# A change to a kernel

A Trainium2 kernel in raw Bass. Each change is traced through the code before it is run; then its result is given, and at the end why.

## The inputs

From the reference program:

~~~python
D_MODEL = 1024
BATCH = 1
SEQ = 512
DEPTH = 2
PLE_DIM = 256
D_FF = 2816
LN_EPS = 1e-5
RMS_EPS = 1e-6
DEEPNORM_ALPHA = (2 * DEPTH) ** 0.25
DEEPNORM_BETA = (8 * DEPTH) ** -0.25
GDN_HEADS = 8
GDN_DK = 64
GDN_DV = 64
GDN_CONV = 4
GDN_CHUNK = 64
SB_HEADS = 4
SB_DIM = 64
MLA_HEADS = 4
MLA_NOPE = 64
MLA_ROPE = 32
MLA_V = 64
MLA_Q_RANK = 256
MLA_KV_RANK = 128
ROPE_BASE = 10000.0
Q_BLOCK = 128
MIX_WIDTH = GDN_HEADS * GDN_DV + SB_HEADS * SB_DIM + MLA_HEADS * MLA_V
IN_WIDTHS = (
    GDN_HEADS * GDN_DK, GDN_HEADS * GDN_DK, GDN_HEADS * GDN_DV,
    GDN_HEADS * GDN_DV,
    GDN_HEADS, GDN_HEADS,
    SB_HEADS * SB_DIM, SB_HEADS * SB_DIM, SB_HEADS * SB_DIM,
    MLA_Q_RANK,
    MLA_KV_RANK + MLA_ROPE,
)
IN_TOTAL = int(sum(IN_WIDTHS))
IN_SPLITS = tuple(int(s) for s in np.cumsum(IN_WIDTHS)[:-1])
GDN_CONV_CH = 2 * GDN_HEADS * GDN_DK + GDN_HEADS * GDN_DV
DEPTH_2 = 1
CHUNK = 64
N_ATTN_HEADS = 8
HEAD_DIM = 64
D_ATTN = N_ATTN_HEADS * HEAD_DIM
def setup_inputs(seed=0):
    out = dict(first_inputs(seed))
    for name, value in second_inputs(seed + 1).items():
        if name != "x":
            out[name + "_2"] = value
    return out
def setup_inputs(seed=0):
    import zlib
    import numpy as np
    out = dict(_drawn_inputs(seed))
    spreads = {}
    factors = {'gdn_norm_w': 7.338,
     'mla_q_norm_w': 8.0,
     'mla_kv_norm_w': 8.0,
     'ffn1_post_g_2': 3.201,
     'lru_conv_b_2': 4.494,
     'lru_b_a_2': 64.0,
     'lru_b_i_2': 37.313,
     'attn_out_g_2': 8.425,
     'lru_out_g_2': 9.827,
     'ffn2_pre_g_2': 3.063,
     'ffn2_post_g_2': 4.179}
    for name, (base, spread) in spreads.items():
        noise = np.random.default_rng([zlib.crc32(name.encode()), seed]).standard_normal(out[name].shape)
        drawn = base * np.exp(spread * noise) if base else spread * noise
        out[name] = __import__('jax').numpy.asarray(drawn.astype(out[name].dtype))
    for name, factor in factors.items():
        out[name] = (out[name] * factor).astype(out[name].dtype)
    return out
~~~

## The kernel

This version passes the check below. Parts that the changes do not touch are left out, as marked.

~~~python
import itertools
import math
from contextlib import ExitStack, contextmanager
import concourse.bass as bass
import numpy as np
from concourse import mybir
F32 = mybir.dt.float32
F32R = mybir.dt.float32r
I32 = mybir.dt.int32
ALU = mybir.AluOpType
ACT = mybir.ActivationFunctionType
AX_X = mybir.AxisListType.X
P = 128
S = 512
NT = S // P
D = 1024
KD = D // P
DEPTH = 2
# ... lines 19 to 28 left out
GH, GD = 8, 64
GC = GH * GD // P
# ... lines 31 to 33 left out
MH, NOPE, ROPE, MV = 4, 64, 32, 64
MQ = NOPE + ROPE
Q_RANK, KV_RANK = 256, 128
# ... lines 37 to 40 left out
IH, ID = 8, 64
# ... lines 42 to 79 left out
def repeat(ap, axis, n):
    wide = ap.unsqueeze(axis)
    shape = list(wide.shape)
    shape[axis] = n
    return wide.broadcast_to(shape)
# ... lines 85 to 88 left out
    def __init__(self):
        self.held = None
# ... lines 91 to 97 left out
    sems = [ctx.enter_context(nc.semaphore(f"{name}_{n}")) for n in names]
    with nc.Block() as block:
        yield (block, *sems)
    for first, last in stretches(s.num for s in sems):
# ... lines 102 to 112 left out
class WeightStream:
    def __init__(self, nc, ctx):
# ... lines 115 to 118 left out
        self.low = sb("w_low", [P, RING * KD * P], F32R)
        sem = lambda n: ctx.enter_context(nc.semaphore(n))
        self.landed = [sem(f"w_landed{j}") for j in range(SLOTS)]
        self.rounded = sem("w_rounded")
        self.split = sem("w_split")
        self.used = sem("w_used")
        self.blocks, self.first = [], 0
# ... lines 126 to 128 left out
        self.at, self.after = [], []
# ... lines 130 to 138 left out
        for n, (begin, end) in enumerate(columns):
# ... lines 140 to 151 left out
    def round_upto(self, act, g):
        while self.n_rounded <= min(g, len(self.blocks) - 1):
            n, kt = self.n_rounded, self.blocks[self.n_rounded][1]
            act.wait_ge(self.landed[n % SLOTS], 16 * (n // SLOTS + 1))
            at_least(act, self.used, self.after[n])
            act.activation(self.high[:, self.place(n, 0, kt)], self.raw[:, n % SLOTS, :kt * P], ACT.Copy).then_inc(self.rounded, 1)
            self.n_rounded += 1
    def split_upto(self, dve, g):
        while self.n_split <= min(g, len(self.blocks) - 1):
            n, kt = self.n_split, self.blocks[self.n_split][1]
            whole = self.place(n, 0, kt)
            dve.wait_ge(self.rounded, n + 1)
            dve.tensor_tensor(self.low[:, whole], self.raw[:, n % SLOTS, :kt * P], self.high[:, whole].bitcast(F32),
                              ALU.subtract).then_inc(self.split, 1)
            self.n_split += 1
    def multiply(self, pe, g, out, x_high, x_low, start, stop, k0=0, ready=None, part=None, order=None):
# ... lines 168 to 189 left out
class Turner:
    names = ["turned", "turned_taken"]
    def __init__(self, nc, ctx, name):
        self.feat = ctx.enter_context(nc.sbuf_tensor(f"{name}_feat", [P, 2, S], F32))
        self.bank = ctx.enter_context(nc.psum_tensor(f"{name}_turned", [P, NT, P], F32))
# ... lines 195 to 205 left out
    def take(self, act, k, out, cols, scale=1.0, at=0):
        act.wait_ge(self.turned, k + 1)
        act.activation(out, self.bank[:, :, at:at + cols], ACT.Copy, scale=scale).then_inc(self.turned_taken, 1)
def nothing(_):
    pass
def split_high(act, rounded, x_high, x, chunks, beside=nothing):
    for k in range(chunks):
        act.activation(x_high[:, k, :], x[:, k, :], ACT.Copy).then_inc(rounded, 1)
        beside(k)
def split_low(dve, rounded, ready, x_low, x_high, x, chunks, beside=nothing):
    for k in range(chunks):
        dve.wait_ge(rounded, k + 1)
        dve.tensor_tensor(x_low[:, k, :], x[:, k, :], x_high[:, k, :].bitcast(F32), ALU.subtract).then_inc(ready, 1)
        beside(k)
class Counted:
    def __init__(self, eng, sem):
        self.eng, self.sem, self.n = eng, sem, 0
    def __call__(self, ins):
        self.n += 1
        ins.then_inc(self.sem, 1)
        self.eng.wait_ge(self.sem, self.n)
class SplitHalves:
    names = ["x_rounded", "x_ready"]
    def __init__(self, x):
        self.x = x
    def signals(self, rounded, ready):
        self.rounded, self.ready = rounded, ready
    def scalar(self, act, x_high, beside=nothing):
        split_high(act, self.rounded, x_high, self.x, KD, beside)
    def vector(self, dve, x_high, x_low, beside=nothing):
        split_low(dve, self.rounded, self.ready, x_low, x_high, self.x, KD, beside)
    def gpsimd(self, pool):
# ... lines 238 to 280 stand in the diff
    def __init__(self, x, r, weight, shift, buffers=None):
        self.x, self.r, self.weight, self.shift, self.buffers = x, r, weight, shift, buffers
    def signals(self, scaled, shifted, rounded, ready):
        self.scaled, self.shifted, self.rounded, self.ready = scaled, shifted, rounded, ready
    def gpsimd(self, pool):
        pass
    def scalar(self, act, x_high, beside=nothing):
        for k in range(KD):
            y = self.buffers[k % 2]
            act.wait_ge(self.scaled, k + 1)
            act.activation(y, y, ACT.Identity, scale=self.weight[:, k:k + 1], bias=self.shift[:, k:k + 1])\
                .then_inc(self.shifted, 1)
            act.wait_ge(self.shifted, k + 1)
            act.activation(x_high[:, k, :], y, ACT.Copy).then_inc(self.rounded, 1)
            beside(k)
    def vector(self, dve, x_high, x_low, beside=nothing):
        for k in range(KD + 1):
            if k < KD:
                at_least(dve, self.ready, k - 1)
                dve.tensor_tensor(self.buffers[k % 2], self.x[:, k, :], self.r[:, :], ALU.mult).then_inc(self.scaled, 1)
            if k:
                dve.wait_ge(self.rounded, k)
# ... lines 303 to 309 stand in the diff
        for j in range(2):
            ws.multiply(pe, g + j, banks[j], x_high, x_low, True, True, ready=ready if j == 0 else None, part=part)
        if part[-1] in third:
            ws.multiply(pe, g + 2, banks[2], x_high, x_low, True, True, part=third[part[-1]])
IN_BLOCKS, OUT_BLOCKS = 2 * KF, 2 * KD
def feed_forward(nc, ws, name, halves, finish, norm, small=(), modulation=None, ahead=None):
    n_ps = 4
    first = ws.claim(IN_BLOCKS + OUT_BLOCKS)
    blocks = IN_BLOCKS + OUT_BLOCKS
    gate, prod = norm[:, 0, :], norm[:, 1, :]
    with ExitStack() as ctx:
# ... lines 321 to 331 left out
            x_high, x_low = sb(inputs, "x_high", KD), sb(inputs, "x_low", KD)
# ... lines 333 to 336 left out
        with stage(nc, name, ["gated", "multiplied", "hid_rounded", "hid_ready", "small_landed", "taken", *names]) as (
# ... lines 338 to 342 left out
            if modulation:
                modulation.signals(*sems[at + len(finish.names):][:len(modulation.names)])
            if ahead:
                ahead.signals(*sems[-len(ahead.names):])
# ... lines 347 to 351 left out
            def _(sp):
# ... lines 353 to 355 left out
                for n in range(blocks):
                    ws.load_upto(sp, first + n + SLOTS)
                    if modulation and n % 2 and n < IN_BLOCKS:
                        modulation.load(sp, n // 2)
                    if ahead and n == IN_BLOCKS:
                        sp.wait_ge(ws.used, first + IN_BLOCKS)
                        ahead.sync(sp)
                if small:
                    sp.wait_ge(small_landed, 16 * len(small))
# ... lines 365 to 372 stand in the diff
                        act.wait_ge(ws.used, first + n + 1)
                        at_least(act, multiplied, pair)
                        act.activation(gate, ps[n % n_ps][:, :], ACT.Silu).then_inc(gated, 1)
                    else:
                        act.wait_ge(multiplied, pair + 1)
                        act.activation(hidden_high[:, pair, :], prod, ACT.Copy).then_inc(hid_rounded, 1)
                for n in range(blocks):
# ... lines 380 to 386 left out
                    if ahead and n == IN_BLOCKS + 6:
                        ahead.scalar(act)
                finish.scalar(act, lambda: ws.round_upto(act, first + blocks + 1))
# ... lines 390 to 397 stand in the diff
                        dve.wait_ge(gated, pair + 1)
# ... lines 399 to 402 left out
                        dve.tensor_tensor(hidden_low[:, pair, :], prod,
                                          hidden_high[:, pair, :].bitcast(F32), ALU.subtract).then_inc(hid_ready, 1)
# ... lines 405 to 423 left out
            def _(pe):
# ... lines 425 to 441 left out
                if ahead:
                    pe.wait_ge(modulation.taken, 1)
# ... lines 444 to 449 left out
class PleAhead:
    names = ["p_landed", "p_rounded", "p_ready"]
    CHUNKS = KD // 2
    def __init__(self, nc, ctx, layer, p):
        self.source = p
        self.banks = [ctx.enter_context(nc.psum_tensor(f"ple_proj{layer}_{j}", [P, S], F32)) for j in range(self.CHUNKS)]
        self.columns, self.origin, self.product_banks = self.banks[0], self.banks[1], self.banks[2:]
# ... lines 457 to 462 left out
        self.landed, self.rounded, self.ready = landed, rounded, ready
    def sync(self, sp):
        sp.dma_start(self.p[:, :, :], self.source).then_inc(self.landed, 16)
    def scalar(self, act):
        act.wait_ge(self.landed, 16)
        split_high(act, self.rounded, self.p_high, self.p, KP)
    def vector(self, dve):
        split_low(dve, self.rounded, self.ready, self.p_low, self.p_high, self.p, KP)
# ... lines 471 to 480 left out
class GatedHalves:
    names = ["x_rounded", "x_ready", "g_squared", "g_summed", "g_logged", "g_inverted", "g_gated", "g_normed"]
    ORDER = (*range(GC, KD), *range(GC))
    def __init__(self, m, const):
        self.m, self.const = m, const
    def allocate(self, nc, ctx, name, banks):
        sb = lambda n, k: ctx.enter_context(nc.sbuf_tensor(f"{name}_{n}", [P, k, S], F32))
        self.sq, self.r, self.banks = sb("gsq", GC), sb("gr", GC), banks
    def signals(self, *sems):
        (self.rounded, self.ready, self.squared, self.summed, self.logged, self.inverted, self.gated, self.normed) = sems
# ... lines 491 to 520 left out
        def low(place):
            k = self.ORDER[place]
            dve.wait_ge(self.rounded, place + 1)
            dve.tensor_tensor(x_low[:, k, :], self.m.o[:, k, :], x_high[:, k, :].bitcast(F32), ALU.subtract).then_inc(self.ready, 1)
# ... lines 525 to 538 left out
class MergeHalves:
    names = ["x_rounded", "x_ready", "m_squared_a", "m_squared_r", "m_summed", "m_logged", "m_inverted", "m_normed"]
    ORDER = tuple(range(KD))
    def __init__(self, m, const):
        self.m, self.const = m, const
    def allocate(self, nc, ctx, name, banks):
        sb = lambda n, k: ctx.enter_context(nc.sbuf_tensor(f"{name}_{n}", [P, k, S], F32))
        self.sq, self.r, self.banks = sb("msq", KD), sb("mr", 2), banks
    def signals(self, *sems):
        (self.rounded, self.ready, self.squared_a, self.squared_r, self.summed, self.logged, self.inverted, self.normed) = sems
# ... lines 549 to 558 left out
    def early(self, pe, block):
# ... lines 560 to 573 left out
    def vector(self, dve, x_high, x_low, beside):
        def low(k):
            dve.wait_ge(self.rounded, k + 1)
            dve.tensor_tensor(x_low[:, k, :], self.m.o[:, k, :], x_high[:, k, :].bitcast(F32), ALU.subtract).then_inc(self.ready, 1)
# ... lines 578 to 586 left out
def out_proj(nc, ws, name, halves, finish):
    n_ps = 4
    first = ws.claim(KD)
    order = halves.ORDER
    with ExitStack() as ctx:
        x_high, x_low = (ctx.enter_context(nc.sbuf_tensor(f"{name}_x_{n}", [P, KD, S], F32R)) for n in ("high", "low"))
# ... lines 593 to 596 left out
        with stage(nc, name, ["taken", *halves.names, *finish.names]) as (block, taken, *sems):
# ... lines 598 to 642 left out
            def _(pool):
                halves.gpsimd(pool)
# ... lines 645 to 654 stand in the diff
        self.origin_after, self.parts_after, self.squares_at = origin_after, parts_after, squares_at
    def signals(self, taken, *sems):
# ... lines 657 to 663 stand in the diff
        self.square = sb("square", self.RING)
        bank = lambda n: ctx.enter_context(nc.psum_tensor(f"{name}_{n}", [P, S], F32))
        self.p_origin = self.p_origin or bank("origin_ps")
        self.p_mean, self.p_var = bank("mean_ps"), bank("var_ps")
    def products(self, used, done, banks):
# ... lines 669 to 674 left out
    def gpsimd(self, pool):
# ... lines 676 to 683 left out
        for m in range(self.moved_first, KD):
            pool.tensor_tensor(h[:, m, :], h[:, m, :], self.origin[:, :], ALU.add).then_inc(self.moved, 1)
        for m in range(self.moved_first):
            pool.wait_ge(self.taken, m + 1)
            pool.tensor_tensor(h[:, m, :], h[:, m, :], self.origin[:, :], ALU.add).then_inc(self.centred, 1)
        for m in range(1, self.last_added + 1):
            if m > self.early:
                self.wait_final(pool, m - 1)
                self.wait_final(pool, m)
                at_least(pool, self.sums_added, m - self.early - 1)
                first = h[:, m - 1, :] if m == self.early + 1 else self.sum[:, :]
                pool.tensor_tensor(self.sum[:, :], first, h[:, m, :], ALU.add).then_inc(self.sums_added, 1)
            pool.wait_ge(self.squared, m + 1)
# ... lines 697 to 706 stand in the diff
        else:
            eng.wait_ge(self.taken, m + 1)
    def take_square(self, act, m):
# ... lines 710 to 712 left out
        act.activation(self.square[:, m % self.RING, :], self.h[:, m, :], ACT.Square).then_inc(self.squared, 1)
    def scalar_beside(self, act, j):
        if j == self.origin_after + 1:
            act.wait_ge(self.origin_done, 1)
            act.activation(self.origin[:, :], self.p_origin[:, :], ACT.Copy, scale=-1.0 / (self.early * P))\
                .then_inc(self.origin_ready, 1)
        for m in self.squares_at.get(j, ()):
            self.take_square(act, m)
    def scalar(self, act, beside):
        for m in range(1 + max(m for ms in self.squares_at.values() for m in ms), KD):
# ... lines 723 to 745 stand in the diff
        pe.wait_ge(self.sq_added, self.last_added)
        pe.matmul(self.p_var[:, :], self.ones, self.sq_sum[:, :], start=True, stop=False)
    def tensor_beside(self, pe, j):
        if j == self.origin_after:
            pe.wait_ge(self.firsts_added, self.early - 1)
            pe.matmul(self.p_origin[:, :], self.ones, self.firsts[:, :], start=True, stop=True).then_inc(self.origin_done, 1)
        if j == self.parts_after:
            self.parts(pe)
    def tensor(self, pe):
        for m in range(self.last_added + 1, KD):
            self.wait_final(pe, m)
            mean = pe.matmul(self.p_mean[:, :], self.ones, self.h[:, m, :], start=False, stop=m == KD - 1)
            if m == KD - 1:
                mean.then_inc(self.mean_done, 1)
# ... lines 760 to 771 stand in the diff
    act.activation(r, r, ACT.Exp, scale=-0.5).then_inc(done, 1)
PLE_LATE = 4
def ple(nc, ws, name, halves, h, p_dram, early):
    first = ws.claim(KD + 1)
# ... lines 776 to 782 left out
        x_high, x_low = sb("x_high", [P, KD, S], F32R), sb("x_low", [P, KD, S], F32R)
# ... lines 784 to 797 left out
                def beside(k):
                    if k in (0, 2):
                        ws.round_upto(act, first + 1 + k // 2)
# ... lines 801 to 812 left out
                def beside(k):
                    if k in (0, 3):
                        ws.split_upto(dve, first + 1 + k // 3)
# ... lines 816 to 846 left out
class StickBreaking:
# ... lines 848 to 850 left out
    LAG = 2
    def __init__(self, nc, ctx, name, m, const, scratch, w, bank):
        self.m, self.const, self.w, self.po = m, const, w, bank
        self.l1, self.z = scratch[:, 0:2, :], scratch[:, 2:4, :]
        self.soft = ctx.enter_context(nc.sbuf_tensor(f"{name}_soft", [P, 2, NT, S], F32R))
        self.sums_of = ctx.enter_context(nc.sbuf_tensor(f"{name}_sums_of", [P, 2, P], F32R))
        self.pz = [ctx.enter_context(nc.psum_tensor(f"{name}_z{j}", [P, S], F32)) for j in range(NT)]
# ... lines 858 to 904 left out
        act.activation(l1, l1, ACT.Ln, bias=1.0).then_inc(self.log_ready, 1)
    def softplus_end(self, dve, n):
        hh, s = self.step(n)
        v = slice(s * P, S)
        high, low = (self.soft[:, half, s, self.columns(hh, s, S - s * P)] for half in range(2))
# ... lines 910 to 934 left out
                pool.tensor_tensor(diagonal, diagonal.bitcast(F32), repeat(self.const["before"], 1, 2), ALU.mult)\
# ... lines 936 to 940 left out
                pool.tensor_tensor(self.w[:, s, d], self.w[:, s, d], self.const["before"], ALU.mult)\
                    .then_inc(self.w_masked, 1)
def mixer_proj(nc, ws, name, x_high, x_low, halves, m, const):
    n_ps = 3
    first = ws.claim(M1_BLOCKS)
# ... lines 946 to 949 left out
    with ExitStack() as ctx:
# ... lines 951 to 955 left out
        with stage(nc, name, ["padded", "taken", "conv_step", "convolved", "activated", "kr_copied", *by_token.names,
# ... lines 957 to 970 left out
            def _(pool):
                pool.memset(cin[:, :, 0:CONV - 1], 0.0).then_inc(padded, 1)
                halves.gpsimd(pool)
# ... lines 974 to 981 stand in the diff
                    slot = n - first_slot
# ... lines 983 to 1015 left out
                    if c >= CONVS:
                        each = CONVS // GC
                        for d in range((c - CONVS) * each, (c - CONVS + 1) * each):
                            act.wait_ge(convolved, d + 1)
# ... lines 1020 to 1027 stand in the diff
                    dve.wait_ge(taken, M1_GDN + c + 1)
                    out, tap = m.gdn[:, c, :], lambda j: m.conv_w[:, c, j:j + 1]
# ... lines 1030 to 1069 left out
class Modulation:
    names = ["ada_landed", "ada_scaled", "ada_gathered", "ada_summed", "ada_taken"]
    def __init__(self, source, mod, c_silu, ones, layer, part, columns=None):
        self.columns = columns
        self.source, self.mod, self.c_silu, self.ones = source, mod, c_silu, ones
        self.at, self.first = ADA_SHARE * layer + ADA_PART * part, ADA_PART * part
    def allocate(self, nc, ctx, name):
        self.raw = ctx.enter_context(nc.sbuf_tensor(f"{name}_ada_raw", [P, KD * P], F32))
        self.gathered = ctx.enter_context(nc.sbuf_tensor(f"{name}_gathered", [P, 2, P], F32))
        self.columns = self.columns or ctx.enter_context(nc.psum_tensor(f"{name}_columns", [P, S], F32))
    def signals(self, landed, scaled, gathered, summed, taken):
        self.landed, self.scaled, self.ready, self.summed, self.taken = landed, scaled, gathered, summed, taken
# ... lines 1082 to 1085 left out
    def scale(self, dve, n):
        if n < ADA_PART:
            raw = self.raw[:, :].rearrange("p (k f) -> p k f", k=KD)
            dve.wait_ge(self.landed, 16 * (n + 1))
            dve.tensor_tensor(raw, raw, repeat(self.c_silu[:, :], 2, P), ALU.mult).then_inc(self.scaled, 1)
# ... lines 1091 to 1103 left out
        part = self.mod[:, bass.ds(self.at, ADA_PART)]
        dve.tensor_tensor(part, self.columns[:, 0:ADA_PART], part, ALU.add).then_inc(self.taken, 1)
class DeltaRule:
# ... lines 1107 to 1111 left out
    def __init__(self, nc, ctx, name, m, const):
        sb = lambda n, *s: ctx.enter_context(nc.sbuf_tensor(f"{name}_{n}", [P, *s], F32))
        unit = (NT, 2, CHUNK)
        self.m, self.const = m, const
# ... lines 1116 to 1121 left out
        bank = lambda n: ctx.enter_context(nc.psum_tensor(f"{name}_{n}", [P, S], F32))
        self.py, self.px, self.pxt, self.free = ([bank(f"{n}{j}") for j in range(2)] for n in ("py", "px", "pxt", "free"))
# ... lines 1124 to 1131 left out
        before = [(step, c) for step in ("exps", "gram", "keys", "values", "fade") for c in range(2)]
# ... lines 1133 to 1185 left out
        bank = self.py[c] if c < 2 else self.free[c % 2]
# ... lines 1187 to 1194 left out
        banks = self.gram_banks(c)
# ... lines 1196 to 1358 left out
        bank = self.py[c] if c < 2 else self.free[c % 2]
# ... lines 1360 to 1392 left out
    def scalar(self, act):
        self.shares(act, {"exps": self.act_exps, "values": self.act_values, "y": self.act_y, "wu": self.act_wu,
                          "b": self.act_b, "out": self.act_out})
# ... lines 1396 to 1435 left out
        banks = [b[:, :].rearrange("p (t x f) -> p t x f", t=NT, x=2) for b in self.gram_banks(c)]
# ... lines 1437 to 1478 left out
        parts = [self.aq_bank(c, u)[:, :].rearrange("p (t x f) -> p t x f", t=NT, x=2) for u in range(2)]
# ... lines 1480 to 1493 left out
    def vector(self, dve):
        self.shares(dve, {"gram": self.dve_gram, "keys": self.dve_keys, "fade": self.dve_fade, "eye": self.dve_eye,
                          "z": self.dve_z, "wu": self.dve_wu, "aq": self.dve_aq, "step": self.dve_step})
# ... lines 1497 to 1513 left out
TWO_PI = 2.0 * math.pi
ROUNDER = 1.5 * 2.0 ** 23
def two_pi_parts():
    parts, rest = [], TWO_PI
    for bits in (9, 11, 24):
        unit = 2.0 ** (math.floor(math.log2(abs(rest))) + 1 - bits)
        part = round(rest / unit) * unit
# ... lines 1521 to 1561 left out
class PairAttention:
    names = ["scored", "dve_step", "added_ready", "max_ready", "exp_ready", "sum_inverted", "diag_ready", "turned", "pt_ready",
             "o_done", "o_taken"]
    LAG, DIMS = 3, 64
# ... lines 1566 to 1568 left out
        bank = lambda n, *s: ctx.enter_context(nc.psum_tensor(f"{name}_{n}", [P, *s], F32))
        self.units = [(g, t) for g in range(pairs) for t in range(NT)]
        self.count, self.pairs, self.scale, self.ident = len(self.units), pairs, scale, const["ident"]
# ... lines 1572 to 1611 left out
    def vector(self, dve, n, own):
        if n < self.count:
            slot = n % self.RING
            dve.wait_ge(self.scored, n + 1)
            at_least(dve, self.turned, 2 * (n - self.RING + 1))
            own(dve.tensor_reduce(self.top[:, slot, :], self.masked(dve, own, n), AX_X, ALU.max))
            dve.tensor_scalar(self.shift[:, slot, :], self.top[:, slot, :], -self.scale, None, ALU.mult).then_inc(self.max_ready, 1)
        if 0 < n <= self.count:
            slot = (n - 1) % self.RING
            dve.wait_ge(self.exp_ready, 2 * n)
            dve.reciprocal(self.inverse[:, slot, :], self.total[:, slot, :]).then_inc(self.inverted, 1)
# ... lines 1623 to 1639 left out
        done = n - self.LAG - 2
# ... lines 1641 to 1652 left out
    def __init__(self, nc, ctx, name, m, const):
        PairAttention.__init__(self, nc, ctx, name, MH // 2, float(MQ) ** -0.5, const, 1)
        self.m, self.causal = m, const["causal"]
# ... lines 1656 to 1672 left out
    def __init__(self, m, const, spare, norms, products, rotations):
        self.m, self.const = m, const
        self.sq, self.rq, self.rkv, self.turned, self.qr = spare[:, 0:3, :], *(spare[:, j, :] for j in range(3, 7))
        self.pn, self.pp, self.pr = norms, products, rotations
# ... lines 1677 to 1786 left out
    def __init__(self, nc, ctx, name, m, const, bank):
        sb = lambda n, *s: ctx.enter_context(nc.sbuf_tensor(f"{name}_{n}", [P, *s], F32))
        self.m, self.const, self.bank = m, const, bank
        self.x, self.na, self.sp, self.ea, self.eb = (sb(n, NT, GH) for n in ("x", "na", "sp", "ea", "eb"))
        self.width = NT * GH
        self.ex, self.sq, self.r = sb("ex", 2 * self.width + N_CHUNKS * GH), m.spare, m.sq
# ... lines 1793 to 1850 left out
        scale = float(GD) ** -0.5 if c < GC else 1.0
# ... lines 1852 to 1854 left out
def latent_attention(nc, name, m, const, dram):
    with ExitStack() as ctx:
        att = LatentAttention(nc, ctx, name, m, const)
        spare = ctx.enter_context(nc.psum_tensor(f"{name}_norms", [P, S], F32))
# ... lines 1859 to 1922 left out
            x_high, x_low = sb(inputs, "x_high", [P, KD, S], F32R), sb(inputs, "x_low", [P, KD, S], F32R)
# ... lines 1924 to 1934 left out
REL_ROW = REL + 1
# ... lines 1936 to 1948 left out
    def __init__(self, x, r, const):
        self.x, self.r, self.ones, self.eps = x, r, const["ones"], const["rms_eps"]
    def signals(self, *sems):
        self.final, self.squared, self.summed, self.logged, self.ready = sems
# ... lines 1953 to 1955 left out
    def scalar(self, act, parts):
        for m in range(KD):
            at_least(act, self.final, 1 + sum(m >= end for end in parts) if parts else 0)
            at_least(act, self.summed, m - self.RING + 1)
            act.activation(self.square[:, m % self.RING, :], self.x[:, m, :], ACT.Square).then_inc(self.squared, 1)
        act.wait_ge(self.summed, KD)
        inverse_root(act, self.r[:, :], self.sum[:, :], self.eps, self.logged, self.ready)
# ... lines 1963 to 1973 left out
        parts = [(0, S), (S, REL_ROW)]
# ... lines 1975 to 1999 left out
    PARTS = ((0, 2), (2, 4), (4, 6), (6, 8))
    def __init__(self, x, weight, const, following, squares_at, out=None):
        self.x, self.weight, self.following, self.squares_at, self.out = x, weight, following, squares_at, out
        self.ones, self.eps = const["ones"], const["rms_eps"]
        self.names = ["squared", "summed", "total_done", "logged", "inverted", "scaled", "added", "out_stored"]
        if following:
            self.names += following.names
    def signals(self, taken, squared, summed, total_done, logged, inverted, scaled, added, out_stored, *sems):
        self.taken, self.squared, self.summed, self.total_done = taken, squared, summed, total_done
        self.logged, self.inverted, self.scaled, self.added, self.out_stored = logged, inverted, scaled, added, out_stored
# ... lines 2010 to 2012 left out
        self.used, self.done, self.banks = used, done, banks
# ... lines 2014 to 2055 left out
        for part, (begin, end) in enumerate(self.PARTS):
# ... lines 2057 to 2061 left out
    def scalar(self, act, beside):
        self.take_square(act, KD - 1)
        beside()
        act.wait_ge(self.total_done, 1)
        inverse_root(act, self.r[:, :], self.sum[:, :], self.eps, self.logged, self.inverted)
        if self.following:
            self.following.scalar(act, [end for _, end in self.PARTS])
# ... lines 2069 to 2078 left out
    def __init__(self, nc, ctx, name, m):
        sb = lambda n, s: ctx.enter_context(nc.sbuf_tensor(f"{name}_{n}", s, F32))
        self.m = m
        self.relu, self.score, self.best = sb("relu", [P, self.RING, S]), sb("score", [P, S]), sb("best", [P, 8])
        self.ps = [ctx.enter_context(nc.psum_tensor(f"{name}_ps{j}", [P, S], F32)) for j in range(self.RING)]
        self.steps = []
        for t in range(1, NT):
            self.steps += [("score", t, i) for i in range(IH)] + [("strike", t, r) for r in range(TOPK // 8)]
            self.steps.append(("mark", t, 0))
# ... lines 2088 to 2091 left out
        done = list(itertools.accumulate(passes[kind] * (t + 1) for kind, t, _ in self.steps))
# ... lines 2093 to 2100 left out
    def scalar(self, act, step):
        kind, t, i = step
        if kind == "score":
            n, w = IH * (t - 1) + i, (t + 1) * P
            act.wait_ge(self.scored, n + 1)
            at_least(act, self.added, n - self.RING + 1)
            act.activation(self.relu[:, n % self.RING, 0:w], self.ps[n % self.RING][:, 0:w], ACT.Relu,
                           scale=float(ID) ** -0.5).then_inc(self.rectified, 1)
# ... lines 2109 to 2140 left out
class Recurrence:
    names = ["lam_negated", "lam_softened", "slopes", "gates_done", "sigmoids", "i_x", "decays", "variance", "rooted", "driven",
             "scanned", "rec_step", "lam_step"]
    def __init__(self, nc, ctx, name, m, banks):
        sb = lambda n: ctx.enter_context(nc.sbuf_tensor(f"{name}_{n}", [P, LC], F32))
        self.m, self.banks = m, banks
        self.lam, self.slope, self.minus, self.twice = (sb(n) for n in ("soft", "slope", "minus", "twice"))
        self.r, self.i, self.th = m.v, m.k, m.gate
        self.a, self.a2 = m.o[:, 0:LC, :], m.o[:, AC:AC + LC, :]
# ... lines 2150 to 2172 left out
        act.activation(lam, lam, ACT.Ln, bias=1.0).then_inc(self.softened, 1)
# ... lines 2174 to 2203 left out
def second_proj(nc, ws, name, x_high, x_low, halves, m, const, small):
    n_ps = 3
    first = ws.claim(M2_BLOCKS)
    with ExitStack() as ctx:
# ... lines 2208 to 2216 left out
        halves.buffers = [chosen.relu[:, j, :] for j in range(2)]
        rec = Recurrence(nc, ctx, name + "_rec", m, [bank[:, :] for bank in chosen.ps])
        gates_at, decays_at, scans_at = {4: (0, 1), 5: (2, 3)}, {6: (0, 1), 7: (2, 3)}, {8: (0, 1), 9: (2, 3)}
        with stage(nc, name, ["padded", "taken", "conv_step", "convolved", "small_landed", "ki_copied", *by_token.names,
# ... lines 2221 to 2237 left out
            def _(pool):
                pool.memset(cin[:, :, 0:CONV - 1], 0.0).then_inc(padded, 1)
                halves.gpsimd(pool)
                chosen.gpsimd(pool)
                pool.wait_ge(chosen.cleared, 2)
# ... lines 2243 to 2250 stand in the diff
                    bank = ps[n % n_ps]
                    if n == M2_K:
                        act.wait_ge(rec.scanned, LC)
                    if n == M2_KI_WI:
                        out = act.activation(m.ki[:, :], bank[:, :], ACT.Copy)
# ... lines 2256 to 2283 left out
                    for step in steps(n):
                        chosen.scalar(act, step)
# ... lines 2286 to 2293 stand in the diff
                    c = n - M2_X
# ... lines 2295 to 2336 left out
class SparseAttention(PairAttention):
    def __init__(self, nc, ctx, name, m, const):
        PairAttention.__init__(self, nc, ctx, name, AH // 2, 1.0, const, 2)
        self.m = m
        self.added = ctx.enter_context(nc.sbuf_tensor(f"{name}_added", [P, 2, 2, S], F32))
# ... lines 2342 to 2344 left out
    def gpsimd(self, pool):
        for n, (g, t) in enumerate(self.units):
# ... lines 2347 to 2350 left out
            bias = self.m.bias[:, 2 * (g - 1):2 * g, :] if g else self.m.bias_first[:, :, :]
# ... lines 2352 to 2397 left out
def second_weights(nc, name, mod, gains, weights):
    with stage(nc, name, ["made"]) as (block, made):
        @block.vector
        def _(dve):
            for part in range(3):
                scale, gate = (mod[:, (3 * part + j) * KD:(3 * part + j + 1) * KD] for j in (1, 2))
# ... lines 2404 to 2407 left out
def build(nc, t, out):
    with ExitStack() as top:
        RETIRED.held = None
        def sb(ctx, n, s, d=F32):
            return ctx.enter_context(nc.sbuf_tensor(n, s, d))
        h = sb(top, "state", [P, KD, S])
        squares = sb(top, "squares", [P, len(CONSTS) * P + len(COMPACT) * CHUNK])
        const = {n: squares[:, k * P:(k + 1) * P] for k, n in enumerate(CONSTS)}
# ... lines 2416 to 2421 left out
        ws = WeightStream(nc, top)
        norm = sb(top, "norm", [P, 2, S])
# ... lines 2424 to 2462 left out
def first_layer(nc, ws, h, m, const, t, ctx, mod, c_silu, layer, norm):
# ... lines 2464 to 2466 left out
    ln = sb(ctx, "ln", [P, 6, KD])
    m.g, m.beta, m.decay, m.after = (sb(ctx, n, [P, NT, GH]) for n in ("g", "beta", "decay", "after"))
    m.total = sb(ctx, "total", [P, S // CHUNK, GC])
    params = [
        (m.conv_w[:, :, :], t["conv_w"]), (m.dt_bias[:, :], t["dt_bias"].broadcast_to([P, GH])),
        (m.a_log[:, :], t["a_log"].broadcast_to([P, GH])), (m.norm_w[:, :], t["gdn_norm"]),
# ... lines 2473 to 2489 stand in the diff
        weights = sb(ctx, "weights", [P, 6, KD])
        second_weights(nc, "b2_weights", mod, gains, weights)
        r = sb(ctx, "r", [P, S])
        following = SquareSum(x, r, const)
# ... lines 2494 to 2498 left out
        def ffn(name, part, small=()):
# ... lines 2500 to 2526 left out
                m.bias = sb(parts, "bias", [P, AH - 2, S])
# ... lines 2528 to 2547 left out
def _columns(w, starts):
    parts = []
# ... lines 2550 to 2553 left out
    return np.concatenate(parts, axis=-1)
# ... lines 2555 to 2567 left out
def _lay_out(i):
# ... lines 2569 to 2573 left out
    mix = _columns(i["mix_w_in"], [(g4, 2 * GH, ROPE), *[(ckv + KV_RANK, ROPE)] * (MH - 1), (sq, P), (sk, P), *chunks(sv, 2),
# ... lines 2575 to 2585 left out
    ln = np.stack([i["ln_g"], i["ln_b"]], axis=2).reshape(DEPTH, 6, D)
# ... lines 2587 to 2627 left out
~~~

## The check

Each version is built for the chip and then run in the instruction-level simulator with its race detector on. The run must end, and the outputs must be finite and agree with the reference within bounds. A version can fail by a data race, a semaphore race, a deadlock, NaN or inf, wrong values, a read of memory that it has not written, or a refusal by the build. The simulator fills memory that was never written with NaN and refuses most reads of bytes that still belong to an earlier tile.

## Change 1, to the kernel above

~~~diff
--- before.py
+++ after.py
@@ -238,43 +238,55 @@
         pass
 class NormHalves:
     names = ["n_centred", "n_scaled", "n_done", "x_rounded", "x_ready"]
-    PARTS = ((0, 1), (1, 2), (2, 4), (4, 6), (6, 8))
-    CENTRED = 4
+    CENTRED = 3
     def __init__(self, h, norm, gain, bias):
         self.h, self.rstd, self.mean, self.gain, self.bias = h, norm[:, 0, :], norm[:, 1, :], gain, bias
     def signals(self, *sems):
         self.centred, self.scaled, self.done, self.rounded, self.ready = sems
     def gpsimd(self, pool):
         pass
+    def apply(self, act, k):
+        return act.activation(self.h[:, k, :], self.h[:, k, :], ACT.Identity, scale=self.gain[:, k:k + 1],
+                              bias=self.bias[:, k:k + 1])
     def scalar(self, act, x_high, beside=nothing):
-        for part, (begin, end) in enumerate(self.PARTS):
-            act.wait_ge(self.scaled, part + 1)
-            for k in range(begin, end):
-                act.activation(self.h[:, k, :], self.h[:, k, :], ACT.Identity, scale=self.gain[:, k:k + 1],
-                               bias=self.bias[:, k:k + 1]).then_inc(self.done, 1)
-                act.wait_ge(self.done, k + 1)
-                act.activation(x_high[:, k, :], self.h[:, k, :], ACT.Copy).then_inc(self.rounded, 1)
-                beside(k)
+        parts = {1: 1, 2: 2, 3: 3, 4: 4, 6: 5}
+        for k in range(KD):
+            if k in parts:
+                act.wait_ge(self.scaled, parts[k])
+            if k:
+                self.apply(act, k).then_inc(self.done, 1)
+                act.wait_ge(self.done, k)
+            act.activation(x_high[:, k, :], self.h[:, k, :], ACT.Copy).then_inc(self.rounded, 1)
+            beside(k)
     def vector(self, dve, x_high, x_low, beside=nothing):
         def low(k):
             dve.wait_ge(self.rounded, k + 1)
             dve.tensor_tensor(x_low[:, k, :], self.h[:, k, :], x_high[:, k, :].bitcast(F32), ALU.subtract)\
                 .then_inc(self.ready, 1)
             beside(k)
-        n_low, n_centred = 0, 0
-        for part, (begin, end) in enumerate(self.PARTS):
+        def centre(begin, end):
             h = self.h[:, begin:end, :]
-            if begin >= self.CENTRED:
-                dve.tensor_tensor(h, h, repeat(self.mean, 1, end - begin), ALU.subtract).then_inc(self.centred, 1)
-                n_centred += 1
-                low(n_low)
-                n_low += 1
-                dve.wait_ge(self.centred, n_centred)
+            return dve.tensor_tensor(h, h, repeat(self.mean, 1, end - begin), ALU.subtract).then_inc(self.centred, 1)
+        def scale(begin, end):
+            h = self.h[:, begin:end, :]
             dve.tensor_tensor(h, h, repeat(self.rstd, 1, end - begin), ALU.mult).then_inc(self.scaled, 1)
-            if part > 1:
-                low(n_low)
-                n_low += 1
-        for k in range(n_low, KD):
+        scale(1, 2)
+        low(0)
+        scale(2, 3)
+        centre(3, 4)
+        low(1)
+        dve.wait_ge(self.centred, 1)
+        scale(3, 4)
+        centre(4, 6)
+        low(2)
+        dve.wait_ge(self.centred, 2)
+        scale(4, 6)
+        low(3)
+        centre(6, 8)
+        low(4)
+        dve.wait_ge(self.centred, 3)
+        scale(6, 8)
+        for k in range(5, KD):
             low(k)
 class ModulatedHalves:
     names = ["x_scaled", "x_shifted", "x_rounded", "x_ready"]
@@ -303,7 +315,7 @@
                 dve.tensor_tensor(x_low[:, k - 1, :], self.buffers[(k - 1) % 2], x_high[:, k - 1, :].bitcast(F32), ALU.subtract)\
                     .then_inc(self.ready, 1)
                 beside(k - 1)
-FIRST = 3
+FIRST, FIRST_AFTER = 3, {0: 1, 3: 2}
 def multiply_first(pe, ws, g, banks, x_high, x_low, ready):
     third = {4: range(0, 2), 6: range(2, 4), 7: range(4, KD)}
     for part in (range(0, 3), *(range(k, k + 1) for k in range(3, KD))):
@@ -365,8 +377,8 @@
                 finish.sync(sp)
             @block.scalar
             def _(act):
-                ws.round_upto(act, first + 1)
-                halves.scalar(act, x_high, lambda k: ws.round_upto(act, first + 2) if k == 2 else None)
+                ws.round_upto(act, first)
+                halves.scalar(act, x_high, lambda k: ws.round_upto(act, first + FIRST_AFTER[k]) if k in FIRST_AFTER else None)
                 def activate(n):
                     pair = n // 2
                     if n % 2 == 0:
@@ -390,8 +402,8 @@
                 ws.round_upto(act, first + blocks + 2)
             @block.vector
             def _(dve):
-                ws.split_upto(dve, first + 1)
-                halves.vector(dve, x_high, x_low, lambda k: ws.split_upto(dve, first + 2) if k == 3 else None)
+                ws.split_upto(dve, first)
+                halves.vector(dve, x_high, x_low, lambda k: ws.split_upto(dve, first + FIRST_AFTER[k]) if k in FIRST_AFTER else None)
                 def combine(n):
                     pair = n // 2
                     if n % 2 == 1:
@@ -645,10 +657,12 @@
                 finish.gpsimd(pool)
 class LayerNorm:
     names = ["firsts_added", "origin_done", "origin_ready", "moved", "centred", "squared", "sq_added", "sums_added", "mean_done",
-             "var_done", "mean_squared", "mean_ready", "var_ready", "logged", "inverted", "centred_end"]
+             "var_done", "mean_squared", "mean_ready", "var_ready", "logged", "inverted", "centred_end", "first_scaled",
+             "first_done"]
     RING = 3
-    def __init__(self, h, factor, norm, const, early, moved_first, last_added, origin_after, parts_after, squares_at, p_origin=None):
-        self.p_origin = p_origin
+    def __init__(self, h, factor, norm, const, early, moved_first, last_added, origin_after, parts_after, squares_at, following,
+                 p_origin=None):
+        self.p_origin, self.following = p_origin, following
         self.h, self.factor, self.rstd, self.mean = h, factor, norm[:, 0, :], norm[:, 1, :]
         self.ones, self.eps = const["ones"], const["ln_eps"]
         self.early, self.moved_first, self.last_added = early, moved_first, last_added
@@ -657,7 +671,7 @@
         self.taken = taken
         (self.firsts_added, self.origin_done, self.origin_ready, self.moved, self.centred, self.squared, self.sq_added,
          self.sums_added, self.mean_done, self.var_done, self.mean_squared, self.mean_ready, self.var_ready, self.logged,
-         self.inverted, self.centred_end) = sems
+         self.inverted, self.centred_end, self.first_scaled, self.first_done) = sems
     def allocate(self, nc, ctx, name):
         sb = lambda n, *s: ctx.enter_context(nc.sbuf_tensor(f"{name}_{n}", [P, *s, S], F32))
         self.firsts, self.origin, self.sum, self.sq_sum, self.var = (sb(n) for n in ("firsts", "origin", "sum", "sq_sum", "var"))
@@ -697,10 +711,6 @@
             at_least(pool, self.sq_added, m - 1)
             first = self.square[:, 0, :] if m == 1 else self.sq_sum[:, :]
             pool.tensor_tensor(self.sq_sum[:, :], first, self.square[:, m % self.RING, :], ALU.add).then_inc(self.sq_added, 1)
-        pool.wait_ge(self.mean_ready, 1)
-        for m in range(2, NormHalves.CENTRED):
-            pool.wait_ge(self.squared, m + 1)
-            self.centre(pool, m)
     def wait_final(self, eng, m):
         if m < self.moved_first:
             eng.wait_ge(self.centred, m + 1)
@@ -723,23 +733,30 @@
             self.take_square(act, m)
         act.wait_ge(self.mean_done, 1)
         act.activation(self.var[:, :], self.p_mean[:, :], ACT.Square, scale=1.0 / D).then_inc(self.mean_squared, 1)
-        act.activation(self.mean, self.p_mean[:, :], ACT.Copy, scale=1.0 / D).then_inc(self.mean_ready, 1)
         beside()
         act.wait_ge(self.var_ready, 1)
         act.activation(self.rstd, self.var[:, :], ACT.Ln, bias=self.eps).then_inc(self.logged, 1)
         act.wait_ge(self.logged, 1)
         act.activation(self.rstd, self.rstd, ACT.Exp, scale=-0.5).then_inc(self.inverted, 1)
+        act.activation(self.mean, self.p_mean[:, :], ACT.Copy, scale=1.0 / D).then_inc(self.mean_ready, 1)
+        act.wait_ge(self.first_scaled, 1)
+        self.following.apply(act, 0).then_inc(self.first_done, 1)
     def vector(self, dve, beside):
+        dve.wait_ge(self.mean_done, 1)
+        dve.wait_ge(self.squared, KD)
+        self.centre(dve, 0, 1)
         dve.wait_ge(self.var_done, 1)
         dve.wait_ge(self.mean_squared, 1)
         dve.scalar_tensor_tensor(self.var[:, :], self.p_var[:, :], 1.0 / D, self.var[:, :], ALU.mult, ALU.subtract)\
             .then_inc(self.var_ready, 1)
-        dve.wait_ge(self.mean_ready, 1)
-        for m in range(2):
-            self.centre(dve, m)
-        beside()
-    def centre(self, eng, m):
-        eng.tensor_tensor(self.h[:, m, :], self.h[:, m, :], self.mean, ALU.subtract).then_inc(self.centred_end, 1)
+        self.centre(dve, 1, NormHalves.CENTRED)
+        dve.wait_ge(self.inverted, 1)
+        dve.wait_ge(self.centred_end, 1)
+        dve.tensor_tensor(self.h[:, 0, :], self.h[:, 0, :], self.rstd, ALU.mult).then_inc(self.first_scaled, 1)
+    def centre(self, dve, begin, end):
+        h = self.h[:, begin:end, :]
+        dve.scalar_tensor_tensor(h, repeat(self.p_mean[:, :], 1, end - begin), -1.0 / D, h, ALU.mult, ALU.add)\
+            .then_inc(self.centred_end, 1)
     def parts(self, pe):
         pe.wait_ge(self.sums_added, self.last_added - self.early)
         pe.matmul(self.p_mean[:, :], self.ones, self.sum[:, :], start=True, stop=False)
@@ -760,12 +777,13 @@
             pe.wait_ge(self.squared, m + 1)
             var = pe.matmul(self.p_var[:, :], self.ones, self.square[:, m % self.RING, :], start=False, stop=m == KD - 1)
         var.then_inc(self.var_done, 1)
-def feed_forward_norm(h, norm, const, p_origin=None):
+def feed_forward_norm(h, norm, const, following, p_origin=None):
     return LayerNorm(h, 0.5, norm, const, early=4, moved_first=4, last_added=6, origin_after=8, parts_after=14,
-                     squares_at={10: (0, 1), 11: (2, 3), 12: (4,), 13: (5,), 14: (6,)}, p_origin=p_origin)
-def mixer_norm(h, norm, const):
+                     squares_at={10: (0, 1), 11: (2, 3), 12: (4,), 13: (5,), 14: (6,)}, following=following,
+                     p_origin=p_origin)
+def mixer_norm(h, norm, const, following):
     return LayerNorm(h, 1.0, norm, const, early=2, moved_first=3, last_added=5, origin_after=2, parts_after=KD - 1,
-                     squares_at={5: (0, 1), 6: (2, 3, 4), 7: (5,)})
+                     squares_at={5: (0, 1), 6: (2, 3, 4), 7: (5,)}, following=following)
 def inverse_root(act, r, total, eps, logged, done):
     act.activation(r, total, ACT.Ln, scale=1.0 / D, bias=eps).then_inc(logged, 1)
     act.wait_ge(logged, 1)
@@ -974,8 +992,8 @@
                 sbr.gpsimd(pool)
             @block.scalar
             def _(act):
-                ws.round_upto(act, first + 1)
-                halves.scalar(act, x_high, lambda k: ws.round_upto(act, first + 2) if k == 2 else None)
+                ws.round_upto(act, first)
+                halves.scalar(act, x_high, lambda k: ws.round_upto(act, first + FIRST_AFTER[k]) if k in FIRST_AFTER else None)
                 sbr.copy_constants(act)
                 for n in range(M1_BLOCKS):
                     ws.round_upto(act, first + n + 1)
@@ -1020,8 +1038,8 @@
                             act.activation(m.gdn[:, d, :], m.gdn[:, d, :], ACT.Silu).then_inc(activated, 1)
             @block.vector
             def _(dve):
-                ws.split_upto(dve, first + 1)
-                halves.vector(dve, x_high, x_low, lambda k: ws.split_upto(dve, first + 2) if k == 3 else None)
+                ws.split_upto(dve, first)
+                halves.vector(dve, x_high, x_low, lambda k: ws.split_upto(dve, first + FIRST_AFTER[k]) if k in FIRST_AFTER else None)
                 own = Counted(dve, conv_step)
                 dve.wait_ge(padded, 1)
                 def convolve(c):
@@ -2243,8 +2261,8 @@
                 rec.gpsimd(pool)
             @block.scalar
             def _(act):
-                ws.round_upto(act, first + 1)
-                halves.scalar(act, x_high, lambda k: ws.round_upto(act, first + 2) if k == 2 else None)
+                ws.round_upto(act, first)
+                halves.scalar(act, x_high, lambda k: ws.round_upto(act, first + FIRST_AFTER[k]) if k in FIRST_AFTER else None)
                 for n in range(M2_BLOCKS):
                     ws.round_upto(act, first + n + 1)
                     act.wait_ge(ws.used, first + n + 1)
@@ -2286,8 +2304,8 @@
             @block.vector
             def _(dve):
                 own = Counted(dve, conv_step)
-                ws.split_upto(dve, first + 1)
-                halves.vector(dve, x_high, x_low, lambda k: ws.split_upto(dve, first + 2) if k == 3 else None)
+                ws.split_upto(dve, first)
+                halves.vector(dve, x_high, x_low, lambda k: ws.split_upto(dve, first + FIRST_AFTER[k]) if k in FIRST_AFTER else None)
                 dve.wait_ge(padded, 1)
                 for n in range(M2_BLOCKS):
                     ws.split_upto(dve, first + max(n + 1, 2))
@@ -2473,17 +2491,17 @@
         (m.q_norm[:, :], t["q_norm"]), (m.kv_norm[:, :], t["kv_norm"]), (ln[:, :, :], t["ln"])]
     m.spare = norm
     modulation = [Modulation(t["w_ada"], mod, c_silu, const["ones"], layer, part) for part in range(2)]
-    normed = lambda k: NormHalves(h, norm, ln[:, 2 * k, :], ln[:, 2 * k + 1, :])
-    feed_forward(nc, ws, f"ffa{layer}", SplitHalves(h), feed_forward_norm(h, norm, const), norm, params, modulation[0])
+    normed = [NormHalves(h, norm, ln[:, 2 * k, :], ln[:, 2 * k + 1, :]) for k in range(3)]
+    feed_forward(nc, ws, f"ffa{layer}", SplitHalves(h), feed_forward_norm(h, norm, const, normed[0]), norm, params, modulation[0])
     with ExitStack() as mixer:
         m.o, m.gdn = sb(mixer, "heads_out", [P, KD, S]), sb(mixer, "gdn", [P, 4 * GC, S])
-        first_mixer(nc, ws, f"mix{layer}", normed(0), m, const, t)
-        out_proj(nc, ws, f"mix_out{layer}", GatedHalves(m, const), mixer_norm(h, norm, const))
+        first_mixer(nc, ws, f"mix{layer}", normed[0], m, const, t)
+        out_proj(nc, ws, f"mix_out{layer}", GatedHalves(m, const), mixer_norm(h, norm, const, normed[1]))
     with ExitStack() as late:
         ahead = PleAhead(nc, late, layer, t["p"])
         modulation[1].columns = ahead.columns
-        feed_forward(nc, ws, f"ffb{layer}", normed(1), feed_forward_norm(h, norm, const, ahead.origin), norm, (), modulation[1], ahead)
-        ple(nc, ws, f"ple{layer}", normed(2), h, t["p"], ahead.banks)
+        feed_forward(nc, ws, f"ffb{layer}", normed[1], feed_forward_norm(h, norm, const, normed[2], ahead.origin), norm, (), modulation[1], ahead)
+        ple(nc, ws, f"ple{layer}", normed[2], h, t["p"], ahead.banks)
 def second_block(nc, ws, x, mod, gains, const, t, norm, out):
     with ExitStack() as ctx:
         sb = lambda c, n, s, d=F32: c.enter_context(nc.sbuf_tensor(f"b2_{n}", s, d))
~~~

### Trace

1. The diff, in order.
 - `NormHalves`: `PARTS` goes and `CENTRED` becomes 3. `apply` is added. `scalar` scales chunks 1..7 only, and `vector` is written out call by call. Touched: `h`, `norm`, sems `centred`, `scaled`, `done`, `rounded`, `ready`.
 - `FIRST_AFTER = {0: 1, 3: 2}` moves the weight rounding and splitting in four projections.
 - `LayerNorm`: new sems `first_scaled`, `first_done`, and a new `following`. Pool no longer centres. ACT copies the mean last and runs `following.apply(act, 0)`. DVE centres chunks 0..2 straight from the PSUM bank `p_mean` and scales chunk 0. `vector` no longer calls `beside`.
 - `feed_forward_norm` and `mixer_norm` take `following`.
 - `first_layer`: `normed` becomes a list of three, handed both to the finishing norm and to the next stage.

2. `NormHalves` counts.
 - DVE issues `scale(1,2)`, `(2,3)`, `(3,4)`, `(4,6)`, `(6,8)`, so `scaled` reaches 1..5. ACT waits `{1: 1, 2: 2, 3: 3, 4: 4, 6: 5}`, which matches.
 - `done` rises at k=1..7 and ACT waits `done >= k`: 1 at k=1, 4 at k=4, 7 at k=7.
 - `rounded` still rises for all eight, and `low(k)` waits k+1.
 - Chunk 0 arrives scaled and shifted by the previous stage and chunks 1, 2 arrive centred. 3, 4-5 and 6-7 are centred here. Each chunk is centred, scaled and applied once.

3. Can DVE read its own fresh centring? The VectorE page (Trainium skill) says the drain does not make a same-engine read-after-write safe. `scale(3,4)` follows `dve.wait_ge(self.centred, 1)`, `scale(4,6)` follows 2, and `scale(6,8)` follows 3. Each wait names the matching `centre`, so this closes.

4. Can the interleaving deadlock? `low(0)` needs `rounded` 1, which ACT gives at k=0 with no `scaled` wait. DVE's `beside(0)` then splits `first + 1`, which needs ACT's rounding of it, issued by ACT's `beside(0)` at the latest, right after that copy. At k=3 ACT needs `scaled` 3, issued before `low(2)`. At k=4 it needs 4, issued before `low(3)`. DVE's split of `first + 2` in `low(3)` needs ACT's rounding of it, issued by ACT's `beside(3)` at the latest. At k=6 ACT needs 5, and `scale(6,8)` follows `low(4)`, which needs only k=4. No cycle.

5. Does dropping `beside` from `LayerNorm.vector` lose a split? `split_upto` runs `while self.n_split <= min(g, ...)`, so the next stage's `split_upto(dve, first)` and `beside(0)` catch up. Raw slots for this stage's blocks are already split by then. It closes.

6. In `LayerNorm`, are all readers of `h[0..2]` finished before DVE overwrites them? `dve.wait_ge(self.mean_done, 1)` follows PE's last mean matmul, itself behind Pool's sums. `dve.wait_ge(self.squared, KD)` covers ACT's eight squares. The Pool wait `squared >= m + 1` that went away is replaced by this stronger one. Closed for `h`.

7. Operands of the new `centre`: `h` is `[P, n, S]`, and `repeat(self.p_mean[:, :], 1, n)` is `[P, n, S]` with one PSUM tensor input, the other in SBUF. The PSUM page allows one PSUM input for VectorE, and the output is 4-byte SBUF. Legal. The value is `h - p_mean / D`.

8. Who else reads `p_mean` meanwhile? ACT, after `act.wait_ge(self.mean_done, 1)`, runs `act.activation(self.var[:, :], self.p_mean[:, :], ACT.Square, ...)`. DVE, after `mean_done` and `squared` at 8, runs `centre(dve, 0, 1)` on the same 2 KiB bank and all 128 partitions. `squared` 8 comes from the instruction before that Square on ACT, so neither read waits for the other. A second pair: `var_ready` is raised before `centre(dve, 1, 3)`, and ACT goes Ln, Exp, then `act.activation(self.mean, self.p_mean[:, :], ...)` with no wait on `centred_end`. The Trainium skill's PSUM page states that ScalarE-read with VectorE-read on one bank and quadrant raises `PSUM_COLLISION`. Whether the detector counts two reads is not shown, so this is a possible fault on its own.

9. Handover of chunk 0. DVE waits `inverted` 1 and `centred_end` 1; the first increment of `centred_end` is `centre(0,1)`, ahead of `centre(1,3)` on the same strict-FIFO queue. It multiplies `h[0]` by `rstd` and raises `first_scaled`; ACT waits on it and applies in place. `h[0]` is ordered. `first_done` and `mean_ready` have no waiter, but the stage end orders them as it did the formerly unwaited `inverted`.

10. `apply` also reads `self.gain[:, k:k + 1]` and `self.bias[:, k:k + 1]`. Who writes those, and is ACT behind the write? They are `ln[:, 2 * k, :]` and `ln[:, 2 * k + 1, :]`. `ln` is filled by the DMA pair `(ln[:, :, :], t["ln"])` in `params`, which is passed as `small` to the stage `ffa{layer}`. That same stage's finish now carries `following=normed[0]`, so the read falls inside the stage that loads the bytes. Before, the first read was in `mix{layer}`, after the stage ended.

11. What orders that DMA with ACT? The printed wait is on the sync queue: `if small: sp.wait_ge(small_landed, 16 * len(small))`, after its loop over all blocks. The weight loads issued in that loop, for which ACT waits through `landed`, come before this wait. ACT's tail waits include `mean_done`, `var_ready`, `logged` and `first_scaled`, raised by PE, DVE and ACT. The DMA page says completion is not FIFO per issuing engine. The left-out lines of the ACT loop cannot be checked, but no printed ACT line waits on `small_landed`, and earlier code had no read of `ln` there.

12. The other users: `mix_out` reads `ln` rows 2, 3 and `ffb` rows 4, 5, in later stages with the load complete. The `ffa` read alone is exposed. The semaphore increase is two names per norm stage, which is small.

13. Forecast. The DVE/ACT hand-offs, counts and shapes hold. Two orderings do not. First is ACT's read of `ln` in `ffa` against the parameter DMA, unordered on every schedule although the bytes would normally have landed, so values would look right. Second is the concurrent `p_mean` bank reads by ACT and DVE. Both belong to the data-race class, and the first is expected to be reported.

Verdict before the run: it fails with a data race (chance of passing: 10 in 100).

### Result

The version failed with a data race.

~~~text
PsumBankConflict: PSUM bank conflict (core 0): DVE READ(ffa0_mean_ps) and the earlier Activation READ(ffa0_mean_ps) both use PSUM bank 6, partitions 0-31, and nothing orders them: the earlier instruction is Activation instruction #126 and engine DVE is only synchronized with Activation instructions through #125.
Prior Instruction I-697 : ACT Activation wait:S[ffa0_mean_done]>=1 out=[dt.float32@ffa0_var_set:[[512, 128], [1, 512]]] in=[dt.float32@ffa0_mean_ps_set:[[512, 128], [1, 512]], 0, 0.0009765625, 0] func=ActivationFunctionType.Square  update:S[ffa0_mean_squared]++1
Current Instruction I-1094 : DVE TensorScalarPtr wait:S[ffa0_squared]>=8 out=[dt.float32@state_set:[[4096, 128], [1, 512]]] in=[dt.float32@ffa0_mean_ps_set:[[512, 128], [1, 512]], -0.0009765625, dt.float32@state_set:[[4096, 128], [1, 512]]] op0=AluOpType.mult reverse0=False op1=AluOpType.add reverse1=False apply_transpose=False is_tensor_scalar_addr=False is_scalar_tensor_tensor=True is_tensor_tensor_scan=False negate_second_output=False  update:S[ffa0_centred_end]++1
~~~

## Trying a fix

Step 8 found this fault: DVE I-1094 is `centre(dve, 0, 1)`, ACT I-697 (#126) the `mean_squared` Square, both on `ffa0_mean_ps`; `squared` >= 8 reaches only #125. The repair must order both of step 8's pairs, and supply the `small_landed` wait missing in steps 10 and 11.

~~~diff
--- before.py
+++ after.py
@@ -399,4 +399,6 @@
                     if ahead and n == IN_BLOCKS + 6:
                         ahead.scalar(act)
+                if small:
+                    act.wait_ge(small_landed, 16 * len(small))
                 finish.scalar(act, lambda: ws.round_upto(act, first + blocks + 1))
                 ws.round_upto(act, first + blocks + 2)
@@ -739,4 +741,5 @@
         act.wait_ge(self.logged, 1)
         act.activation(self.rstd, self.rstd, ACT.Exp, scale=-0.5).then_inc(self.inverted, 1)
+        act.wait_ge(self.centred_end, 2)
         act.activation(self.mean, self.p_mean[:, :], ACT.Copy, scale=1.0 / D).then_inc(self.mean_ready, 1)
         act.wait_ge(self.first_scaled, 1)
@@ -745,7 +748,7 @@
         dve.wait_ge(self.mean_done, 1)
         dve.wait_ge(self.squared, KD)
+        dve.wait_ge(self.mean_squared, 1)
         self.centre(dve, 0, 1)
         dve.wait_ge(self.var_done, 1)
-        dve.wait_ge(self.mean_squared, 1)
         dve.scalar_tensor_tensor(self.var[:, :], self.p_var[:, :], 1.0 / D, self.var[:, :], ALU.mult, ALU.subtract)\
             .then_inc(self.var_ready, 1)
~~~

`mean_squared` now precedes the first centring, and `centred_end` >= 2 follows both centrings before ACT copies the mean. No cycle arises: the Square needs only `mean_done`, and DVE raises both counts before it waits for `inverted`. ACT also waits for the full `small_landed` count before reading `ln`. No semaphore or buffer is added. The remaining risk is a left-out DMA issued late, or another fault hidden behind the bank conflict. Chance of passing: 85 in 100.

The patched version passed the check.

The run confirms that the patched version, not run on a chip, passes. The two PSUM waits cure the bank conflict; they give up the overlap of DVE's first centring with ACT's Square and of ACT's mean copy with the centring of chunks 1 and 2. The `small_landed` wait was not tested alone: that it was "missing" is a guess at left-out lines of ACT and of the engines it waits for, so it may be more order than needed.

## Why change 1 failed

The Trainium skill's PSUM page decides it: two engines may not access one bank and quadrant together, two reads included. ScalarE-read with VectorE-read raised `PSUM_COLLISION` there, mostly with wrong data, so on a chip such reads can return wrong data wherever they overlap. Before the change, `LayerNorm.vector` waited for `mean_ready` and read the SBUF copy `self.mean`, never `p_mean`, so DVE had no part in that bank.

The trace in hindsight. Step 8 decided it: it named this pair and saw that "`squared` 8 comes from the instruction before that Square on ACT". The message settles its doubt whether two reads count. No run tested its second pair alone; the patched version orders it with `centred_end`.

Step 13 is false where it says of the `ln` read that "the first is expected to be reported": the report names the second ordering of that step. Its "unordered on every schedule", and step 12's "The `ffa` read alone is exposed", are not established. They rest on step 11's inference about `landed`, which is not established, and on the ACT lines that step 11 says cannot be checked. The first run stopped at the bank conflict, on a DVE instruction that comes before `first_scaled`, for which ACT's `ln` read waits; the patched version passed with a wait in front of that read. So neither run tells whether the read was exposed. Step 5's remark on raw slots also rested on left-out lines. Step 1 miscounts, which decides nothing: the diff uses `FIRST_AFTER` in three functions, `feed_forward`, `mixer_proj` and `second_proj`, not in "four projections".

To carry over. When a change lets VectorE read a PSUM bank that ScalarE also reads, check that semaphores order each pair of their accesses that share a quadrant of it, in whichever direction, since a wait on the matmul and on an earlier ScalarE instruction leaves read against read open.
